# Attention scores rebuilt on half-array row tiles: key and query splitting, half-swapped key copies, score PSUM layout

A Trainium2 kernel in Tile, reviewed for correctness before it was run.

## The reference

~~~python
import math
import jax
import jax.numpy as jnp
from jax import lax
import numpy as np
D_MODEL = 1024
BATCH = 1
SEQ = 512
DEPTH = 2
N_MIXERS = 2
N_POOL_LAYERS = (DEPTH + 1) // 2
N_ATTN_LAYERS = DEPTH // 2
POOL_WINDOWS = (2, 4, 8, 16)
N_POOL_GROUPS = len(POOL_WINDOWS)
POOL_GC = D_MODEL // N_POOL_GROUPS
HEAD_DIM = 64
N_HEADS = D_MODEL // HEAD_DIM
N_KV_HEADS = 4
N_GROUPS = N_HEADS // N_KV_HEADS
WINDOW = 128
BLOCK = 128
QKV_DIM = (N_HEADS + 2 * N_KV_HEADS) * HEAD_DIM
D_FF = 2816
CONV_W = 3
RMS_EPS = 1e-6
kernel_name = "hybrid_pool_swa_sink_alibi_convffn"
def rms_norm(x, g):
    xf = x.astype(jnp.float32)
    y = xf * lax.rsqrt(jnp.mean(xf * xf, axis=-1, keepdims=True) + RMS_EPS)
    return (y * g.astype(jnp.float32)).astype(x.dtype)
def alibi_slopes(n_heads):
    h = jnp.arange(1, n_heads + 1, dtype=jnp.float32)
    return jnp.exp2(-8.0 / n_heads * h)
def pool_mixer(h, w, b, scale):
    B, S, D = h.shape
    hf = h.astype(jnp.float32)
    csum = jnp.cumsum(hf, axis=1)
    t1 = jnp.arange(1, S + 1)
    outs = []
    for gi, win in enumerate(POOL_WINDOWS):
        sl = slice(gi * POOL_GC, (gi + 1) * POOL_GC)
        c = csum[..., sl]
        lo = jnp.pad(c, ((0, 0), (win, 0), (0, 0)))[:, :S]
        count = jnp.minimum(t1, win).astype(jnp.float32)
        mean = (c - lo) / count[None, :, None]
        outs.append(mean - hf[..., sl])
    p = jnp.stack(outs, axis=2).astype(h.dtype)
    y = jnp.einsum('bsgc,gcd->bsgd', p, w) + b
    return y.reshape(B, S, D) * scale
def swa_sink_attention(h, w_qkv, b_qkv, sinks, w_o):
    B, S, _ = h.shape
    nb = S // BLOCK
    qkv = h @ w_qkv + b_qkv
    q = qkv[..., :N_HEADS * HEAD_DIM].reshape(B, nb, BLOCK, N_KV_HEADS, N_GROUPS, HEAD_DIM)
    k = qkv[..., N_HEADS * HEAD_DIM:(N_HEADS + N_KV_HEADS) * HEAD_DIM].reshape(B, S, N_KV_HEADS, HEAD_DIM)
    v = qkv[..., (N_HEADS + N_KV_HEADS) * HEAD_DIM:].reshape(B, S, N_KV_HEADS, HEAD_DIM)
    def band(t):
        tp = jnp.pad(t, ((0, 0), (BLOCK, 0), (0, 0), (0, 0)))[:, :S]
        prev = tp.reshape(B, nb, BLOCK, N_KV_HEADS, HEAD_DIM)
        cur = t.reshape(B, nb, BLOCK, N_KV_HEADS, HEAD_DIM)
        return jnp.concatenate([prev, cur], axis=2)
    kb, vb = band(k), band(v)
    scores = jnp.einsum('bnqkgd,bnskd->bnkgqs', q, kb).astype(jnp.float32) * (HEAD_DIM ** -0.5)
    qi = jnp.arange(BLOCK)[:, None]
    kj = jnp.arange(2 * BLOCK)[None, :]
    dist = qi + BLOCK - kj
    key_pos = jnp.arange(nb)[:, None] * BLOCK - BLOCK + jnp.arange(2 * BLOCK)[None, :]
    mask = ((dist >= 0) & (dist < WINDOW))[None] & (key_pos >= 0)[:, None, :]
    slopes = alibi_slopes(N_HEADS).reshape(N_KV_HEADS, N_GROUPS)
    bias = -slopes[:, :, None, None] * dist.astype(jnp.float32)[None, None]
    scores = jnp.where(mask[None, :, None, None], scores + bias, -jnp.inf)
    sink = sinks.astype(jnp.float32).reshape(N_KV_HEADS, N_GROUPS)[None, None, :, :, None, None]
    m = jnp.maximum(jnp.max(scores, axis=-1, keepdims=True), sink)
    p = jnp.exp(scores - m)
    denom = jnp.sum(p, axis=-1, keepdims=True) + jnp.exp(sink - m)
    probs = (p / denom).astype(v.dtype)
    o = jnp.einsum('bnkgqs,bnskd->bnqkgd', probs, vb).reshape(B, S, N_HEADS * HEAD_DIM)
    return o @ w_o
def conv_glu_ffn(h, w_in, conv_w, conv_b, w_out):
    u = h @ w_in
    c = lax.conv_general_dilated(
        u, conv_w[:, None, :].astype(u.dtype), window_strides=(1,),
        padding=[(CONV_W - 1, 0)], dimension_numbers=('NWC', 'WIO', 'NWC'),
        feature_group_count=2 * D_FF) + conv_b
    a, g = c[..., :D_FF], c[..., D_FF:]
    return (a * jax.nn.silu(g)) @ w_out
def setup_inputs(seed: int = 0) -> dict:
    key = jax.random.key(seed)
    ks = jax.random.split(key, 16)
    f32 = jnp.float32
    nrm = lambda k, shape, s: jax.random.normal(k, shape, f32) * s
    return {
        "x": nrm(ks[0], (BATCH, SEQ, D_MODEL), 1.0),
        "pool_w": nrm(ks[1], (N_POOL_LAYERS, N_POOL_GROUPS, POOL_GC, POOL_GC), POOL_GC ** -0.5),
        "pool_b": nrm(ks[2], (N_POOL_LAYERS, N_POOL_GROUPS, POOL_GC), 0.02),
        "pool_scale": 1.0 + nrm(ks[3], (N_POOL_LAYERS, D_MODEL), 0.05),
        "attn_w_qkv": nrm(ks[4], (N_ATTN_LAYERS, D_MODEL, QKV_DIM), D_MODEL ** -0.5),
        "attn_b_qkv": nrm(ks[5], (N_ATTN_LAYERS, QKV_DIM), 0.02),
        "attn_sinks": nrm(ks[6], (N_ATTN_LAYERS, N_HEADS), 0.5),
        "attn_w_o": nrm(ks[7], (N_ATTN_LAYERS, N_HEADS * HEAD_DIM, D_MODEL), (N_HEADS * HEAD_DIM) ** -0.5),
        "norm_mix": 1.0 + nrm(ks[8], (DEPTH, D_MODEL), 0.05),
        "norm_ffn": 1.0 + nrm(ks[9], (DEPTH, D_MODEL), 0.05),
        "ffn_w_in": nrm(ks[10], (DEPTH, D_MODEL, 2 * D_FF), D_MODEL ** -0.5),
        "ffn_conv_w": nrm(ks[11], (DEPTH, CONV_W, 2 * D_FF), CONV_W ** -0.5),
        "ffn_conv_b": nrm(ks[12], (DEPTH, 2 * D_FF), 0.02),
        "ffn_w_out": nrm(ks[13], (DEPTH, D_FF, D_MODEL), D_FF ** -0.5),
        "norm_f": 1.0 + nrm(ks[14], (D_MODEL,), 0.05),
    }
def reference(x, pool_w, pool_b, pool_scale, attn_w_qkv, attn_b_qkv, attn_sinks, attn_w_o,
              norm_mix, norm_ffn, ffn_w_in, ffn_conv_w, ffn_conv_b, ffn_w_out, norm_f):
    h = x
    for i in range(DEPTH):
        hn = rms_norm(h, norm_mix[i])
        j = i // N_MIXERS
        if i % N_MIXERS == 0:
            mix = pool_mixer(hn, pool_w[j], pool_b[j], pool_scale[j])
        else:
            mix = swa_sink_attention(hn, attn_w_qkv[j], attn_b_qkv[j], attn_sinks[j], attn_w_o[j])
        h = h + mix
        hn = rms_norm(h, norm_ffn[i])
        h = h + conv_glu_ffn(hn, ffn_w_in[i], ffn_conv_w[i], ffn_conv_b[i], ffn_w_out[i])
    return rms_norm(h, norm_f)
_drawn_inputs = setup_inputs
def setup_inputs(seed=0):
    import zlib
    import numpy as np
    out = dict(_drawn_inputs(seed))
    spreads = {}
    factors = {'pool_b': 2.841, 'attn_b_qkv': 4.116, 'attn_sinks': 3.635, 'ffn_conv_b': 3.384}
    for name, (base, spread) in spreads.items():
        noise = np.random.default_rng([zlib.crc32(name.encode()), seed]).standard_normal(out[name].shape)
        drawn = base * np.exp(spread * noise) if base else spread * noise
        out[name] = jnp.asarray(drawn.astype(out[name].dtype))
    for name, factor in factors.items():
        out[name] = (out[name] * factor).astype(out[name].dtype)
    return out
~~~

## The kernel before

This version passed the check below.

~~~python
from contextlib import ExitStack
import concourse.bass as bass
import concourse.tile as tile
from concourse import mybir
from concourse._compat import with_exitstack
from concourse.masks import make_identity
F32 = mybir.dt.float32
F32R = mybir.dt.float32r
I32 = mybir.dt.int32
AF = mybir.ActivationFunctionType
ALU = mybir.AluOpType
AX = mybir.AxisListType
P = 128
D = 1024
S = 512
NC = D // P
NT = S // P
WINDOWS = (2, 4, 8, 16)
BW = P + 16
FF = 2816
NF = FF // P
NFH = NF // 2
HD = 64
NH = 16
NKV = 4
EPS = 1e-6
MASKED = -1.0e32
V_PB = 0
V_PS = V_PB + NC
V_NM = V_PS + NC
V_NFF = V_NM + 2 * NC
V_NFIN = V_NFF + 2 * NC
V_BQKV = V_NFIN + NC
V_CW = V_BQKV + 12
V_CB = V_CW + 2 * 3 * 2 * NF
V_BV = V_CB + 2 * 2 * NF
V_SINK = V_BV + 256
NV = V_SINK + NH
@with_exitstack
def trunk(ctx: ExitStack, tc: tile.TileContext, x_tok, x_t, vecs, w_pool, w_kq, w_v, w_o, w_in, w_out, out_a, out_b):
    nc = tc.nc
    V, A, G, T = nc.vector, nc.scalar, nc.gpsimd, nc.tensor
    PSUM = bass.MemoryType.PSUM
    cst = ctx.enter_context(tc.tile_pool(name="cst", bufs=1))
    wp = ctx.enter_context(tc.tile_pool(name="wp", bufs=4))
    xp = ctx.enter_context(tc.tile_pool(name="xp", bufs=NC))
    sm = ctx.enter_context(tc.tile_pool(name="sm", bufs=2))
    def small(pool, n, words, dt=F32, **kw):
        return pool.tile([P, words], dt, **kw)[:, :n]
    pp = ctx.enter_context(tc.tile_pool(name="pp", bufs=1, space=PSUM))
    banks = [pp.tile([P, S], F32, name=f"bank{i}") for i in range(8)]
    rings = {}
    def bank(tag):
        rings[tag].append(rings[tag].pop(0))
        return banks[rings[tag][-1]]
    def mm3(ps, w, x, start, stop, **kw):
        (wh, wl), (xh, xl) = w, x
        T.matmul(ps, lhsT=wh, rhs=xh, start=start, stop=False, **kw)
        T.matmul(ps, lhsT=wh, rhs=xl, start=False, stop=False, **kw)
        T.matmul(ps, lhsT=wl, rhs=xh, start=False, stop=stop, **kw)
    def fetch(src, n, name):
        raw = wp.tile([P, 1024], F32, tag="raw", name=f"{name}_raw", bufs=3)
        nc.sync.dma_start(raw[:, :n], src)
        return raw
    def weights(src, n, name, eng=None, raw=None):
        raw = raw or fetch(src, n, name)
        h = wp.tile([P, 1024], F32R, tag="wh", name=f"{name}_h")
        l = wp.tile([P, 1024], F32R, tag="wl", name=f"{name}_l")
        A.activation(h[:, :n], raw[:, :n], AF.Copy)
        (eng or V).tensor_tensor(l[:, :n], raw[:, :n], h[:, :n].bitcast(F32), ALU.subtract)
        return h, l
    def part(w, k, m=P):
        return tuple(t[:, k * m : (k + 1) * m] for t in w)
    def in_weights(layer, j, s, eng=None, raw=None):
        return weights(w_in[layer, j, s], D, f"wi{layer}_{j}_{s}", eng, raw)
    def out_weights(layer, half, m):
        w = [
            weights(w_out[layer, half, m, :, a * P : b * P], (b - a) * P, f"wo{layer}_{half}_{m}_{a}")
            for a, b in ((0, 6), (6, NFH))
        ]
        return [part(w[k // 6], k % 6) for k in range(NFH)]
    def kept_weights(layer, half, m):
        res = []
        for a in range(0, NFH, 4):
            n = (min(a + 4, NFH) - a) * P
            raw = fetch(w_out[layer, half, m, :, a * P : a * P + n], n, f"wk{m}_{a}")
            h = xp.tile([P, S], F32R, tag="xh", name=f"wk{m}_{a}_h")
            l = xp.tile([P, S], F32R, tag="xl", name=f"wk{m}_{a}_l")
            A.activation(h[:, :n], raw[:, :n], AF.Copy)
            V.tensor_tensor(l[:, :n], raw[:, :n], h[:, :n].bitcast(F32), ALU.subtract)
            res += [part((h, l), k) for k in range(n // P)]
        return res
    eps = small(cst, 1, 32, name="eps")
    V.memset(eps, EPS)
    def load_root(x, name):
        A.activation(small(sm, 1, 32, tag="root", name=name), x, AF.Sqrt)
    load_root(eps, "root0")
    first = tc.tile_pool(name="first", bufs=1)
    fst = first.__enter__()
    xt = fst.tile([P, NT, D], F32, name="xt")
    for i in range(NT):
        nc.sync.dma_start(xt[:, i, :], x_tok[i * P : (i + 1) * P, :])
    vec = small(cst, NV, -(-NV // 64) * 64, name="vec")
    wpool_raw = [fst.tile([P, 1024], F32, name=f"wpool{g}_raw") for g in range(2)]
    for g in range(2):
        nc.sync.dma_start(wpool_raw[g], w_pool[:, g * 1024 : (g + 1) * 1024])
    nc.sync.dma_start(vec, vecs)
    h = [xp.tile([P, S], F32, tag="h", name=f"h{c}") for c in range(NC)]
    def col(i):
        return vec[:, i : i + 1]
    ident = cst.tile([P, P], F32, name="ident")
    make_identity(nc, ident)
    rc = small(fst, 16, 64, name="rc")
    for t in range(15):
        G.memset(rc[:, t : t + 1], 1.0 / (t + 1))
    band = fst.tile([P, 8, BW], F32, name="band")
    for edge in (True, False):
        for g, w in enumerate(WINDOWS):
            b = band[:, 4 * edge + g, :]
            G.memset(b, 1.0 / w)
            G.affine_select(b, b, [[1, BW]], ALU.is_ge, 0.0, base=0, channel_multiplier=-1)
            G.affine_select(b, b, [[-1, BW]], ALU.is_ge, 0.0, base=w - 1, channel_multiplier=1)
            G.affine_select(b, b, [[1, BW]], ALU.not_equal, 1.0 / w - 1.0, base=0, channel_multiplier=-1)
            if edge:
                f = b[:, : w - 1]
                G.affine_select(f, rc[:, : w - 1], [[1, w - 1]], ALU.is_ge, 0.0, base=0, channel_multiplier=-1)
                G.tensor_tensor(f, f, ident[:, : w - 1], ALU.subtract)
    ones = cst.tile([P, P], F32, name="ones")
    G.memset(ones, 1.0)
    def rsqrt_mean(dst, ssq, n, root=False):
        def tmp(k, dt=F32):
            return small(sm, n, 16, dt, tag=f"rs_{k}", name=f"rs_{k}", bufs=4)
        v = tmp("v")
        y = tmp("y")
        if root:
            A.activation(y, ssq, AF.Sqrt, bias=eps, scale=1.0 / D)
            V.tensor_scalar(v, ssq, -0.5 / D, -0.5 * EPS, ALU.mult, ALU.add)
            V.reciprocal(y, y)
        else:
            V.tensor_scalar(v, ssq, 1.0 / D, EPS, ALU.mult, ALU.add)
            sh = tmp("i", I32)
            V.tensor_scalar(sh, v.bitcast(I32), 1, None, ALU.logical_shift_right)
            V.tensor_scalar(y.bitcast(I32), sh, -1.0, float(0x5F3759DF), ALU.mult, ALU.add)
            V.tensor_scalar(v, v, -0.5, None, ALU.mult)
        t = tmp("t")
        steps = 1 if root else 3
        for it in range(steps):
            z = dst if it == steps - 1 else y
            if n == 1:
                V.scalar_tensor_tensor(t, y, y, v, ALU.mult, ALU.mult)
            else:
                V.tensor_tensor(t, y, y, ALU.mult)
                V.tensor_tensor(t, t, v, ALU.mult)
            V.scalar_tensor_tensor(z, t, 1.5, y, ALU.add, ALU.mult)
    class Norm:
        def __init__(self, name):
            self.name = name
            self.acc = None
        def square(self, c, lo, hi):
            sq = sm.tile([P, S], F32, tag="sq", name=f"{self.name}_sq{c}_{lo}")
            A.activation(sq[:, lo:hi], h[c][:, lo:hi], AF.Square)
            return sq
        def add(self, c, lo=0, hi=S, eng=G):
            if self.acc is None:
                self.acc = sm.tile([P, S], F32, tag="sqa", name=f"{self.name}_acc", bufs=1)
                A.activation(self.acc[:, lo:hi], h[c][:, lo:hi], AF.Square)
                return
            sq = self.square(c, lo, hi)
            eng.tensor_tensor(self.acc[:, lo:hi], self.acc[:, lo:hi], sq[:, lo:hi], ALU.add)
        def stats(self, ps, tiles=range(NT)):
            n = len(tiles)
            for i, j in enumerate(tiles):
                T.matmul(ps[:, 2 * i : 2 * i + 2], lhsT=self.acc[:, j * P : (j + 1) * P], rhs=ones[:, :2], start=True, stop=True)
            r = small(sm, NT, 32, tag="r", name=f"{self.name}_r")
            rsqrt_mean(r[:, :n], ps[:, : 2 * n].rearrange("p (a b) -> p a b", b=2)[:, :, 0], n)
            return r
        def spread(self, ps, r, tiles=range(NT)):
            dg = sm.tile([P, S], F32, tag="sq", name=f"{self.name}_d")
            for i, j in enumerate(tiles):
                sl = slice(j * P, (j + 1) * P)
                V.tensor_scalar(dg[:, sl], ident, r[:, i : i + 1], None, ALU.mult)
                T.matmul(ps[:, sl], lhsT=ones, rhs=dg[:, sl], start=True, stop=True)
            rb = sm.tile([P, S], F32, tag="rb", name=f"{self.name}_rb", bufs=1)
            lo, hi = tiles[0] * P, (tiles[-1] + 1) * P
            A.activation(rb[:, lo:hi], ps[:, lo:hi], AF.Copy)
            return rb
    def split_scaled(src, g, name):
        xh = xp.tile([P, S], F32R, tag="xh", name=f"{name}_h")
        xl = xp.tile([P, S], F32R, tag="xl", name=f"{name}_l")
        A.activation(xh, src, AF.Copy, scale=g)
        V.scalar_tensor_tensor(xl, src, g, xh.bitcast(F32), ALU.mult, ALU.subtract)
        return xh, xl
    def pool_mixer(norm, xs, ws):
        r0 = small(fst, NT, 32, name="r0")
        ss0 = small(fst, NT, 32, name="ss0")
        warm = small(fst, BW, 192, name="warm")
        V.memset(warm, 0.0)
        for i in range(12):
            T.matmul(banks[-1][:, :BW], lhsT=warm[:, :P], rhs=warm, start=True, stop=True)
        for i in range(NT):
            junk = fst.tile([P, D], F32, tag="junk", name=f"junk{i}")
            A.activation(junk, xt[:, i, :], AF.Square, accum_out=ss0[:, i : i + 1])
            rsqrt_mean(r0[:, i : i + 1], ss0[:, i : i + 1], 1, root=True)
            V.tensor_scalar(xt[:, i, :], xt[:, i, :], r0[:, i : i + 1], None, ALU.mult)
            n = min(BW, S - i * P)
            for c in range(NC):
                T.matmul(
                    banks[c][:, i * P : i * P + n],
                    lhsT=xt[:, i, c * P : (c + 1) * P],
                    rhs=band[:, (0 if i else 4) + c // 2, :n],
                    start=(i == 0),
                    stop=(i == NT - 1),
                    skip_group_check=True,
                )
        wpool = []
        for g in range(4):
            raw = wpool_raw[g // 2][:, (g % 2) * 512 : (g % 2 + 1) * 512]
            hh = fst.tile([P, 512], F32R, name=f"wpool{g}_h")
            ll = fst.tile([P, 512], F32R, name=f"wpool{g}_l")
            A.activation(hh, raw, AF.Copy)
            G.tensor_tensor(ll, raw, hh.bitcast(F32), ALU.subtract)
            wpool.append((hh, ll))
        pre = [(0, 1), (0, 0), (1, 1), (1, 0)]
        raws = [fetch(w_in[0, j, t], D, f"wi0_{j}_{t}") for j, t in pre[:3]] + [None]
        for c in range(NC):
            nc.sync.dma_start(h[c], x_t[:, c, :])
        pool_x = []
        for c in range(NC):
            pool_x.append(split_scaled(banks[c], col(V_NM + c), f"px{c}"))
            if c % 2:
                ws.append(in_weights(0, *pre[c // 2], G, raws[c // 2]))
        bs = small(cst, NC, 64, name="bs")
        V.tensor_tensor(bs, vec[:, V_PB : V_PB + NC], vec[:, V_PS : V_PS + NC], ALU.mult)
        for c in range(NC):
            A.activation(h[c], h[c], AF.Identity, bias=bs[:, c : c + 1])
            g = c // 2
            ps = bank("ps")
            for k in range(2):
                w = tuple(t[:, k * 256 + (c % 2) * P :][:, :P] for t in wpool[g])
                mm3(ps, w, pool_x[2 * g + k], k == 0, k == 1)
            V.scalar_tensor_tensor(h[c], ps, col(V_PS + c), h[c], ALU.mult, ALU.add)
            xs.append(split_scaled(h[c], col(V_NFF + c), f"f0x{c}"))
            norm.add(c)
    def conv_chunk(fp, layer, ps, rb, m, name):
        u = fp.tile([P, S], F32, tag="u", name=f"{name}_u", bufs=3)
        V.tensor_tensor(u, ps, rb, ALU.mult)
        cw = [col(V_CW + (layer * 3 + t) * 2 * NF + m) for t in range(3)]
        t = fp.tile([P, S], F32, tag="t", name=f"{name}_t", bufs=4)
        A.activation(t, u, AF.Identity, bias=col(V_CB + layer * 2 * NF + m), scale=cw[2])
        V.scalar_tensor_tensor(t[:, 1:], u[:, : S - 1], cw[1], t[:, 1:], ALU.mult, ALU.add)
        V.scalar_tensor_tensor(t[:, 2:], u[:, : S - 2], cw[0], t[:, 2:], ALU.mult, ALU.add)
        return t
    def mlp_in(fp, layer, half, xs, norm, rb, ws0=None):
        todo = [(j, s) for j in range(half * NFH, (half + 1) * NFH) for s in (1, 0)]
        groups = [[t] for t in todo] if rb is not None else [todo[:4]] + [[t] for t in todo[4:]]
        z, conv, pend, r = [], {}, [], None
        for group in groups:
            ws = ws0 or [in_weights(layer, j, s) for j, s in group]
            ws0 = None
            pss = [bank("ps") for j, s in group]
            for k in range(NC):
                for w, ps in zip(ws, pss):
                    mm3(ps, part(w, k), xs[k], k == 0, k == NC - 1)
            pend += zip(group, pss)
            if rb is None:
                if r is None:
                    r = norm.stats(bank("aux"))
                    continue
                rb = norm.spread(bank("aux"), r)
            for (j, s), ps in pend:
                conv[s] = conv_chunk(fp, layer, ps, rb, s * NF + j, f"c{layer}_{j}_{s}")
                if s == 1:
                    A.activation(conv[1], conv[1], AF.Silu)
                    continue
                zz = fp.tile([P, S], F32, tag="zz", name=f"zz{layer}_{j}")
                V.tensor_tensor(zz, conv[0], conv[1], ALU.mult)
                zh = fp.tile([P, S], F32R, tag="zh", name=f"zh{layer}_{j}", bufs=NFH + 2)
                zl = fp.tile([P, S], F32R, tag="zl", name=f"zl{layer}_{j}", bufs=NFH + 2)
                A.activation(zh, zz, AF.Copy)
                V.tensor_tensor(zl, zz, zh.bitcast(F32), ALU.subtract)
                z.append((zh, zl))
            pend = []
        return z, rb
    def mlp_out(layer, half, z, after):
        for m in range(NC):
            w = out_weights(layer, half, m)
            ps = bank("ps")
            for k in range(NFH):
                mm3(ps, w[k], z[k], k == 0, k == NFH - 1)
            V.tensor_tensor(h[m], ps, h[m], ALU.add)
            if after is not None:
                after(m)
    norm0, norm1, norm2, norm3 = (Norm(f"n{i}") for i in range(4))
    xs0, xs1, xs2 = [], [], []
    def after0(m):
        xs1.append(split_scaled(h[m], col(V_NM + NC + m), f"ax{m}"))
        norm1.add(m)
    rings.update(ps=[0, 1, 2, 3, 4, 5], aux=[6, 7])
    ws0 = []
    pool_mixer(norm0, xs0, ws0)
    first.__exit__(None, None, None)
    with tc.tile_pool(name="fp0", bufs=2) as fp:
        z, rb = mlp_in(fp, 0, 0, xs0, norm0, None, ws0)
        mlp_out(0, 0, z, None)
        z, rb = mlp_in(fp, 0, 1, xs0, None, rb)
        mlp_out(0, 1, z, after0)
    rings.update(t=[6, 7], s=[2, 3, 4], pj=[5, 0], av=[1])
    with tc.tile_pool(name="ap", bufs=2) as ap:
        dist = ap.tile([P, 2 * P], F32, name="dist", bufs=1)
        G.iota(dist, [[1, 2 * P]], base=-P, channel_multiplier=-1, allow_small_or_imprecise_dtypes=True)
        G.affine_select(dist, dist, [[-1, 2 * P]], ALU.is_ge, MASKED, base=P, channel_multiplier=1)
        G.affine_select(dist, dist, [[1, 2 * P]], ALU.is_gt, MASKED, base=0, channel_multiplier=-1)
        slopes = [2.0 ** (-8.0 / NH * (i + 1)) for i in range(NH)]
        qs = small(ap, NC, 32, name="qs", bufs=1)
        for i in range(NH):
            G.memset(qs[(i % 2) * HD : (i % 2 + 1) * HD, i // 2 : i // 2 + 1], HD**-0.5 / slopes[i])
        bqs = small(ap, NC, 32, name="bqs", bufs=1)
        V.tensor_tensor(bqs, vec[:, V_BQKV : V_BQKV + 8], qs, ALU.mult)
        vh = ap.tile([P, NT, 9 * HD], F32R, name="vh", bufs=1)
        vl = ap.tile([P, NT, 9 * HD], F32R, name="vl", bufs=1)
        for t in (vh, vl):
            G.memset(t.bitcast(F32), 0.0)
        nsink = small(ap, NH, 64, name="nsink", bufs=1)
        V.tensor_scalar(nsink, vec[:, V_SINK : V_SINK + NH], -1.0, None, ALU.mult)
        def proj(i, ps, ks=range(NC), w=None):
            w = w or weights(w_kq[i], D, f"kq{i}", G if i > 3 else V)
            for k in ks:
                mm3(ps, part(w, k), xs1[k], k == 0, k == NC - 1)
            return w
        kps = [bank("t") for c in range(2)]
        kw = [weights(w_kq[i], D, f"kq{i}") for i in range(2)]
        w0 = weights(w_kq[2], D, "kq2")
        wv = [weights(w_v[:, :1024], 1024, "wv0")]
        for k in range(NC):
            for c in range(2):
                proj(c, kps[c], [k], kw[c])
        r = norm1.stats(bank("av"))
        qps = bank("pj")
        proj(2, qps, w=w0)
        rb = norm1.spread(bank("s"), r)
        wv.append(weights(w_v[:, 1024:], 1024, "wv1"))
        vps = [bank("s") for a in range(2)]
        for j in range(NT):
            for k in range(NC):
                xk = tuple(t[:, j * P : (j + 1) * P] for t in xs1[k])
                wk = part(wv[k // 4], k % 4, 256)
                mm3(vps[j // 2][:, (j % 2) * 256 : (j % 2 + 1) * 256], xk, wk, k == 0, k == NC - 1)
        ku = []
        for c in range(2):
            u = ap.tile([P, S], F32, name=f"ku{c}", bufs=1)
            V.tensor_tensor(u, kps[c], rb, ALU.mult)
            V.tensor_scalar(u, u, col(V_BQKV + 8 + c), None, ALU.add)
            ku.append(u)
        def keys(n):
            src = slice((n % 2) * HD, (n % 2 + 1) * HD)
            dst = slice((1 - n % 2) * HD, (2 - n % 2) * HD)
            u = ku[n // 2]
            kh = ap.tile([P, S], F32R, tag="kh", name=f"kh{n}")
            kl = ap.tile([P, S], F32R, tag="kl", name=f"kl{n}")
            A.activation(kh[src], u[src], AF.Copy)
            V.tensor_tensor(kl[src], u[src], kh[src].bitcast(F32), ALU.subtract)
            A.activation(kh[dst], u[src], AF.Copy)
            V.tensor_copy(kl[dst], kl[src].bitcast(F32))
            return kh, kl
        def queries(c, ps):
            u = sm.tile([P, S], F32, tag="sq", name=f"q{c}_u")
            V.tensor_tensor(u, ps, rb, ALU.mult)
            A.activation(u, u, AF.Identity, scale=qs[:, c : c + 1], bias=bqs[:, c : c + 1])
            res = []
            for par in range(2):
                src = slice(par * HD, (par + 1) * HD)
                dst = slice((1 - par) * HD, (2 - par) * HD)
                t = ap.tile([P, S], F32R, tag="q", name=f"q{c}_{par}", bufs=8)
                A.activation(t[src], u[src], AF.Copy)
                V.tensor_tensor(t[dst], u[src], t[src].bitcast(F32), ALU.subtract)
                res.append(t)
            return res
        key = {0: keys(0)}
        q = {0: queries(0, qps)}
        qps = bank("pj")
        proj(3, qps)
        for j in range(NT):
            ps = vps[j // 2][:, (j % 2) * 256 : (j % 2 + 1) * 256]
            vv = ap.tile([P, 256], F32, tag="vv", name=f"vv{j}", bufs=1)
            V.scalar_tensor_tensor(vv, ps, r[:, j : j + 1], vec[:, V_BV : V_BV + 256], ALU.mult, ALU.add)
            dh, dl = (t[:, j, : 8 * HD].rearrange("p (n z d) -> p n z d", n=4, z=2)[:, :, 1, :] for t in (vh, vl))
            v4 = vv.rearrange("p (n d) -> p n d", n=4)
            A.activation(dh, v4, AF.Copy)
            V.tensor_tensor(dl, v4, dh.bitcast(F32), ALU.subtract)
        q[1] = queries(1, qps)
        oh = ap.tile([P, NC, S], F32R, name="oh", bufs=1)
        ol = ap.tile([P, NC, S], F32R, name="ol", bufs=1)
        wo_w, wo_ps = {}, {}
        def fill_q(c):
            st = {}
            for k in range(NC):
                if k == 0:
                    st["ps"] = bank("pj")
                    st["w"] = None
                st["w"] = proj(2 + c, st["ps"], [k], st["w"])
                if k == NC - 1:
                    q[c] = queries(c, st["ps"])
                yield
        def wo_steps(m, ks):
            for k in ks:
                mm3(wo_ps[m], part(wo_w[m], k), (oh[:, k, :], ol[:, k, :]), k == 0, k == NC - 1)
                yield
        def fill_wo(m, tag, ks):
            if m not in wo_w:
                wo_w[m] = weights(w_o[m], D, f"wo{m}", G if m < 4 else V)
                wo_ps[m] = bank(tag)
            yield from wo_steps(m, ks)
        def work():
            for c in range(2, NC):
                for _ in fill_q(c):
                    yield 0
            for m, ks in ((0, range(4)), (1, range(4)), (0, range(4, 6)), (1, range(4, 6))):
                yield 2 * ks.stop
                for _ in fill_wo(m, "pj", ks):
                    yield 2 * ks.stop
            for m in range(2, 4):
                yield NU
                for _ in fill_wo(m, "s", range(6)):
                    yield NU
        units = [(n, b) for n in range(NKV) for b in range(NT)]
        NU = len(units)
        todo = work()
        need, done = [0], [0]
        def fill(upto, have):
            while done[0] < upto and need[0] <= have:
                need[0] = next(todo, 100)
                done[0] += 1
        def scores(n, b):
            w = P if b == 0 else 2 * P
            neg = small(ap, 4, 32, tag="neg", name=f"neg{n}{b}", bufs=3)
            den = small(ap, 4, 16, tag="den", name=f"den{n}{b}", bufs=3)
            es = small(ap, 4, 16, tag="es", name=f"es{n}{b}", bufs=3)
            sink = nsink[:, 4 * n : 4 * n + 4]
            kk = max(b - 1, 0) * P
            sc = []
            for pr in range(2):
                ps = bank("s")
                st = ap.tile([P, 2, 2 * P], F32, tag="sc", name=f"sc{n}{b}{pr}", bufs=6)
                for par in range(2):
                    o = ps[:, par * 256 : par * 256 + 256]
                    qt = q[2 * n + pr][par][:, b * P : (b + 1) * P]
                    for x, kt in enumerate(key[n]):
                        T.matmul(o, lhsT=qt, rhs=kt[:, kk : kk + 256], start=x == 0, stop=x == 1)
                for par in range(2):
                    i = 2 * pr + par
                    V.tensor_tensor_reduce(
                        out=st[:, par, :w],
                        in0=ps[:, par * 256 : par * 256 + w],
                        in1=dist[:, 2 * P - w :],
                        scale=-slopes[4 * n + i],
                        scalar=sink[:, i : i + 1],
                        op0=ALU.add,
                        op1=ALU.min,
                        accum_out=neg[:, i : i + 1],
                    )
                sc.append(st)
            G.tensor_tensor(es, neg, sink, ALU.subtract)
            heads = [sc[i // 2][:, i % 2, :w] for i in range(4)]
            for i, t in enumerate(heads):
                A.activation(t, t, AF.Exp, bias=neg[:, i : i + 1], scale=-1.0, accum_out=den[:, i : i + 1])
            A.activation(es, es, AF.Exp)
            V.tensor_tensor(den, den, es, ALU.add)
            V.reciprocal(den, den)
            for i, t in enumerate(heads):
                G.tensor_scalar(t, t, den[:, i : i + 1], 1.0, ALU.mult, ALU.mult)
            return sc
        def transposed(n, b, sc):
            pt = []
            for kb in range(1 if b == 0 else 2):
                ps = bank("t")
                for i in range(4):
                    T.transpose(ps[:, i * P : (i + 1) * P], sc[i // 2][:, i % 2, kb * P : (kb + 1) * P], ident)
                th = ap.tile([P, S], F32R, tag="th", name=f"th{n}{b}{kb}")
                tl = ap.tile([P, S], F32R, tag="tl", name=f"tl{n}{b}{kb}")
                A.activation(th, ps, AF.Copy)
                V.tensor_tensor(tl, ps, th.bitcast(F32), ALU.subtract)
                pt.append((th, tl))
            return pt
        def weighted(n, b, pt):
            ps = bank("av")[:, : 2 * P]
            steps = [(kb, par) for kb in range(len(pt)) for par in range(2)]
            for i, (kb, par) in enumerate(steps):
                j = b - len(pt) + 1 + kb
                c0 = (2 * n + 1) * HD - par * HD
                vw = tuple(t[:, j, c0 : c0 + P] for t in (vh, vl))
                px = tuple(t.rearrange("p (a z q) -> p a z q", a=2, z=2)[:, :, par, :] for t in pt[kb])
                mm3(ps, vw, px, i == 0, i == len(steps) - 1)
            p2 = ps.rearrange("p (a q) -> p a q", a=2)
            dh, dl = (t[:, 2 * n : 2 * n + 2, b * P : (b + 1) * P] for t in (oh, ol))
            A.activation(dh, p2, AF.Copy)
            V.tensor_tensor(dl, p2, dh.bitcast(F32), ALU.subtract)
        RATE = 4
        sc, pt = {}, {}
        for i in range(NU + 3):
            base = i * RATE
            have = max(i - 3, 0) if i < NU else NU
            if i < NU:
                n, b = units[i]
                if b == 0:
                    fill(2 * n * NC, 0)
                sc[i] = scores(n, b)
                if b == 2 and n + 1 < NKV:
                    key[n + 1] = keys(n + 1)
            fill(base + 2 * RATE / 3, have)
            if 0 <= i - 3 < NU:
                weighted(*units[i - 3], pt.pop(i - 3))
                have += 1
            if 0 <= i - 2 < NU:
                pt[i - 2] = transposed(*units[i - 2], sc.pop(i - 2))
            fill(base + RATE, have)
        fill(1000, NU)
        for m in range(NC):
            for _ in fill_wo(m, "t", range(6, NC) if m in wo_w else range(NC)):
                pass
            V.tensor_tensor(h[m], wo_ps[m], h[m], ALU.add)
            xs2.append(split_scaled(h[m], col(V_NFF + NC + m), f"f1x{m}"))
            norm2.add(m)
    HS = S // 2
    with tc.tile_pool(name="fp1", bufs=2) as fp:
        rings.update(ps=[5, 0, 1, 2, 3, 4], aux=[6, 7])
        z, rb = mlp_in(fp, 1, 0, xs2, norm2, None)
        mlp_out(1, 0, z, None)
        z, rb = mlp_in(fp, 1, 1, xs2, None, rb)
        rings.update(y=[6, 7], aux=[4, 5])
        tok = [[banks[2 * j + a] for a in range(2)] for j in range(2)]
        hg = [fp.tile([P, S], F32, tag="hg", name=f"hg{m}", bufs=NC) for m in range(NC)]
        def chunk(m, w, lo, hi):
            ps = bank("y")[:, lo:hi]
            for k in range(NFH):
                mm3(ps, w[k], tuple(t[:, lo:hi] for t in z[k]), k == 0, k == NFH - 1)
            V.tensor_tensor(h[m][:, lo:hi], ps, h[m][:, lo:hi], ALU.add)
            if hi == HS or m < NC - 1:
                scale_chunk(m, lo, hi)
        def scale_chunk(m, lo, hi):
            A.activation(hg[m][:, lo:hi], h[m][:, lo:hi], AF.Copy, scale=col(V_NFIN + m))
        def turn(m):
            for j in range(2):
                o = tok[j][m // 4][:, (m % 4) * P : (m % 4 + 1) * P]
                T.transpose(o, hg[m][:, HS + j * P : HS + (j + 1) * P], ident)
        NB = NC - 3
        for m in range(NB):
            chunk(m, out_weights(1, 1, m), 0, S)
            norm3.add(m)
            if m:
                turn(m - 1)
            else:
                load_root(norm3.acc[:, :1], "root1")
        w = {m: (kept_weights if m == NB else out_weights)(1, 1, m) for m in range(NB, NC)}
        for m in range(NB, NC):
            chunk(m, w[m], 0, HS)
            norm3.add(m, 0, HS)
            if m == NB:
                turn(NB - 1)
        for m in range(NB, NC):
            chunk(m, w[m], HS, S)
            if m == NB:
                ra = norm3.stats(bank("aux"), range(2))
            elif m == NB + 1:
                rb = norm3.spread(bank("aux"), ra, range(2))
                turn(NB)
                for c in range(NC):
                    o = fp.tile([P, HS], F32, tag="o", name=f"o{c}", bufs=4)
                    G.tensor_tensor(o, hg[c][:, :HS], rb[:, :HS], ALU.mult)
                    nc.sync.dma_start(out_a[c], o)
            if m < NC - 1:
                norm3.add(m, HS, S, V)
        turn(NC - 2)
        sq = norm3.square(NC - 1, HS, S)
        scale_chunk(NC - 1, HS, S)
        ps = bank("aux")
        for x, t in enumerate((norm3.acc, sq)):
            for j in range(2):
                T.matmul(
                    ps[:, 2 * j : 2 * j + 2],
                    lhsT=t[:, HS + j * P : HS + (j + 1) * P],
                    rhs=ones[:, :2],
                    start=x == 0 and j == 0,
                    stop=x == 1,
                    skip_group_check=True,
                )
        turn(NC - 1)
        r = small(sm, NT, 32, tag="r", name="n3b_r")
        for j in range(2):
            rsqrt_mean(r[:, j : j + 1], ps[:, 2 * j : 2 * j + 1], 1, root=True)
        for j in range(2):
            for a in range(2):
                o = fp.tile([P, S], F32, tag="ob", name=f"ob{j}{a}", bufs=4)
                if a:
                    A.activation(o, tok[j][a], AF.Copy, scale=r[:, j : j + 1])
                else:
                    V.tensor_scalar(o, tok[j][a], r[:, j : j + 1], None, ALU.mult)
                nc.sync.dma_start(out_b[j * P : (j + 1) * P, a * S : (a + 1) * S], o)
def kernel(**inputs):
    import numpy as np
    import concourse.bacc as bacc
    from concourse.bass_utils import run_bass_kernel_spmd
    a = {k: np.asarray(v) for k, v in inputs.items()}
    def cols(v):
        v = v.reshape(-1, v.shape[-1] // P, P)
        return v.transpose(2, 0, 1).reshape(P, -1)
    b_qkv = a["attn_b_qkv"][0]
    vecs = np.concatenate(
        [
            cols(a["pool_b"].reshape(1, D)),
            cols(a["pool_scale"]),
            cols(a["norm_mix"]),
            cols(a["norm_ffn"]),
            cols(a["norm_f"].reshape(1, D)),
            cols(b_qkv.reshape(1, -1)),
            cols(a["ffn_conv_w"].reshape(6, 2 * FF)),
            cols(a["ffn_conv_b"]),
            np.broadcast_to(b_qkv[None, -256:], (P, 256)),
            np.broadcast_to(a["attn_sinks"], (P, NH)),
        ],
        axis=1,
    )
    def tiles(w, k, m):
        n = w.shape[1] // m
        return w.reshape(k, P, n, m).transpose(2, 1, 0, 3).reshape(n, P, k * m)
    x = a["x"][0]
    w_qkv = a["attn_w_qkv"][0]
    kq = tiles(w_qkv[:, :1280], NC, P)
    w_in = np.stack([tiles(w, NC, P).reshape(2, NF, P, D).transpose(1, 0, 2, 3) for w in a["ffn_w_in"]])
    w_out = np.stack([np.stack([tiles(w[i * FF // 2 : (i + 1) * FF // 2], NFH, P) for i in range(2)]) for w in a["ffn_w_out"]])
    arrays = {
        "x_tok": x,
        "x_t": x.reshape(S, NC, P).transpose(2, 1, 0),
        "vecs": vecs,
        "w_pool": a["pool_w"][0].reshape(4, 2, P, 256).transpose(2, 0, 1, 3).reshape(P, 2048),
        "w_kq": np.concatenate([kq[8:], kq[:8]]),
        "w_v": tiles(w_qkv[:, 1280:], NC, 256)[0],
        "w_o": tiles(a["attn_w_o"][0], NC, P),
        "w_in": w_in,
        "w_out": w_out,
    }
    arrays = {k: np.ascontiguousarray(v) for k, v in arrays.items()}
    nc = bacc.Bacc("TRN2", target_bir_lowering=False, num_devices=1)
    args = [nc.dram_tensor(k, v.shape, mybir.dt.from_np(v.dtype), kind="ExternalInput").ap() for k, v in arrays.items()]
    out_a = nc.dram_tensor("out_a", (NC, P, S // 2), F32, kind="ExternalOutput").ap()
    out_b = nc.dram_tensor("out_b", (S // 2, D), F32, kind="ExternalOutput").ap()
    with tile.TileContext(nc) as tc:
        trunk(tc, *args, out_a, out_b)
    r = run_bass_kernel_spmd(nc, [arrays], core_ids=[0])
    a, b = (np.asarray(r.results[0][k]) for k in ("out_a", "out_b"))
    return np.concatenate([a.reshape(D, S // 2).T, b], axis=0).reshape(1, S, D)
~~~

## The change

The score product is moved from full 128-row contractions over stacked high and low halves to 64-row contractions, so that the two heads of a query chunk can run side by side in the two row halves of the PE array. Queries and keys are split once into float32r high and low tiles over all 128 partitions, and the score is formed from three terms: high-high, low-high and high-low. A key head that sits in the other half from its query is supplied by a half-swapped copy, made by SBUF-to-SBUF DMA on the sync queue. Each head parity gets its own PSUM bank, so that concurrent row tiles never write the same bank.

~~~diff
--- before.py
+++ after.py
@@ -350,32 +350,29 @@
             u = ap.tile([P, S], F32, name=f"ku{c}", bufs=1)
             V.tensor_tensor(u, kps[c], rb, ALU.mult)
             V.tensor_scalar(u, u, col(V_BQKV + 8 + c), None, ALU.add)
             ku.append(u)
-        def keys(n):
-            src = slice((n % 2) * HD, (n % 2 + 1) * HD)
-            dst = slice((1 - n % 2) * HD, (2 - n % 2) * HD)
-            u = ku[n // 2]
-            kh = ap.tile([P, S], F32R, tag="kh", name=f"kh{n}")
-            kl = ap.tile([P, S], F32R, tag="kl", name=f"kl{n}")
-            A.activation(kh[src], u[src], AF.Copy)
-            V.tensor_tensor(kl[src], u[src], kh[src].bitcast(F32), ALU.subtract)
-            A.activation(kh[dst], u[src], AF.Copy)
-            V.tensor_copy(kl[dst], kl[src].bitcast(F32))
-            return kh, kl
+        def keys(c):
+            res = []
+            kh = ap.tile([P, S], F32R, tag="kh", name=f"kh{c}")
+            kl = ap.tile([P, S], F32R, tag="kl", name=f"kl{c}")
+            A.activation(kh, ku[c], AF.Copy)
+            V.tensor_tensor(kl, ku[c], kh.bitcast(F32), ALU.subtract)
+            for t, tag in ((kh, "ksh"), (kl, "ksl")):
+                x = ap.tile([P, S], F32R, tag=tag, name=f"{tag}{c}")
+                for a in range(2):
+                    nc.sync.dma_start(x[a * HD : (a + 1) * HD], t[(1 - a) * HD : (2 - a) * HD])
+                res.append((t, x))
+            return res
         def queries(c, ps):
             u = sm.tile([P, S], F32, tag="sq", name=f"q{c}_u")
             V.tensor_tensor(u, ps, rb, ALU.mult)
             A.activation(u, u, AF.Identity, scale=qs[:, c : c + 1], bias=bqs[:, c : c + 1])
-            res = []
-            for par in range(2):
-                src = slice(par * HD, (par + 1) * HD)
-                dst = slice((1 - par) * HD, (2 - par) * HD)
-                t = ap.tile([P, S], F32R, tag="q", name=f"q{c}_{par}", bufs=8)
-                A.activation(t[src], u[src], AF.Copy)
-                V.tensor_tensor(t[dst], u[src], t[src].bitcast(F32), ALU.subtract)
-                res.append(t)
-            return res
+            th = ap.tile([P, S], F32R, tag="qh", name=f"q{c}_h", bufs=4)
+            tl = ap.tile([P, S], F32R, tag="ql", name=f"q{c}_l", bufs=4)
+            A.activation(th, u, AF.Copy)
+            V.tensor_tensor(tl, u, th.bitcast(F32), ALU.subtract)
+            return th, tl
         key = {0: keys(0)}
         q = {0: queries(0, qps)}
         qps = bank("pj")
         proj(3, qps)
@@ -437,21 +434,28 @@
             es = small(ap, 4, 16, tag="es", name=f"es{n}{b}", bufs=3)
             sink = nsink[:, 4 * n : 4 * n + 4]
             kk = max(b - 1, 0) * P
             sc = []
+            ps = [bank("s") for par in range(2)]
             for pr in range(2):
-                ps = bank("s")
+                for x, (y, z) in enumerate(((0, 0), (1, 0), (0, 1))):
+                    for par in range(2):
+                        rows = slice(par * HD, (par + 1) * HD)
+                        T.matmul(
+                            ps[par][:, pr * 256 : pr * 256 + 256],
+                            lhsT=q[2 * n + pr][y][rows, b * P : (b + 1) * P],
+                            rhs=key[n // 2][z][(par + n) % 2][rows, kk : kk + 256],
+                            start=pr == 0 and x == 0,
+                            stop=x == 2,
+                            skip_group_check=True,
+                        )
+            for pr in range(2):
                 st = ap.tile([P, 2, 2 * P], F32, tag="sc", name=f"sc{n}{b}{pr}", bufs=6)
-                for par in range(2):
-                    o = ps[:, par * 256 : par * 256 + 256]
-                    qt = q[2 * n + pr][par][:, b * P : (b + 1) * P]
-                    for x, kt in enumerate(key[n]):
-                        T.matmul(o, lhsT=qt, rhs=kt[:, kk : kk + 256], start=x == 0, stop=x == 1)
                 for par in range(2):
                     i = 2 * pr + par
                     V.tensor_tensor_reduce(
                         out=st[:, par, :w],
-                        in0=ps[:, par * 256 : par * 256 + w],
+                        in0=ps[par][:, pr * 256 : pr * 256 + w],
                         in1=dist[:, 2 * P - w :],
                         scale=-slopes[4 * n + i],
                         scalar=sink[:, i : i + 1],
                         op0=ALU.add,
@@ -503,10 +507,10 @@
                 n, b = units[i]
                 if b == 0:
                     fill(2 * n * NC, 0)
                 sc[i] = scores(n, b)
-                if b == 2 and n + 1 < NKV:
-                    key[n + 1] = keys(n + 1)
+                if b == 0 and n == 0:
+                    key[1] = keys(1)
             fill(base + 2 * RATE / 3, have)
             if 0 <= i - 3 < NU:
                 weighted(*units[i - 3], pt.pop(i - 3))
                 have += 1
~~~

## The check

The check is the build for the chip, then a run in the instruction-level simulator with its race detector on. The run must end, and the outputs must be finite and agree with the reference within bounds. The ways it can end:

A. it passes
B. a data race: two accesses to the same memory (SBUF, PSUM or DRAM) that nothing orders, a PSUM bank conflict among them
C. a semaphore race: a wait that different increments can meet, or an increment or clear that is not ordered with a wait and can change what the wait sees
D. deadlock or hang: instructions wait on each other for ever, whether the build finds the cycle, the simulator stops, or the run times out
E. NaN or inf turns up in an output or on the way
F. wrong values: finite, but they differ from the reference by more than the check allows
G. a read of memory that was never written or still holds another tile's data, or an access out of bounds
H. the build refuses the kernel: no space, an operand or instruction that the hardware rules do not allow, or a check of the builder such as low-precision accumulation
I. the chip stops the program with an error

## The review, before the run

**The new DMAs (highest risk).** `keys(c)` issues `nc.sync.dma_start(x[a * HD : (a + 1) * HD], t[(1 - a) * HD : (2 - a) * HD])`. Here `x` is `ap.tile([P, S], F32R, ...)`, and `t` is `kh` or `kl`, also F32R.

The Trainium skill's page "DMA: Bandwidth & Descriptors" says that a float32r source is read as float32. A float32r destination therefore always counts as a cast, casts belong to the GpSimd queue alone, and the build enforces this. The sync queue is a hardware-descriptor queue, so this is a casting DMA on a queue that may not cast.

Every other transfer in the kernel has F32 on both sides: `raw`, `xt`, `h`, `vec`, `wpool_raw`, `o`. The version that passed therefore says nothing in favour of this form. Neither side has `.bitcast(F32)`.

**SBUF space (second, independent).** Bytes per partition while `ap` is open:
- `cst`: 4,224.
- `wp`: 3×4096 + 8×4096 = 45,056.
- `xp`: 24×2048 = 49,152.
- `sm`: 9,728. The outer pools come to 108,160.
- `ap` before the change, 103,680 in all:
  - `vh`/`vl` 18,432 and `oh`/`ol` 32,768
  - `q` 16,384 and `sc` 12,288
  - `kh`/`kl` 8,192 and `th`/`tl` 8,192
  - `ku` 4,096, with about 3.3 KB of small tiles

The old total is 211,840. The Trainium skill's page "SBUF — State Buffer" gives about 208 KiB usable, which is 212,992, so only about 1.1 KB was free.

The change swaps `q` (8 slots) for `qh`/`ql` (4+4), which is neutral. It adds `ksh` and `ksl` at the pool's `bufs=2`, which is 4×2048 = 8,192. The new total is 220,032, about 7 KB over. Nothing else in `ap` shrinks.

**Half selection.** `x` half `a` holds `t` half `1-a`. Key head `n` sits in half `n % 2`, and index `(par + n) % 2` picks the plain tile when that equals `par`, otherwise the swapped one. Correct for all four combinations.

**Score terms.** `((0, 0), (1, 0), (0, 1))` gives qh·kh, ql·kh and qh·kl. The dropped ql·kl is second order, and `mm3` already drops the same term elsewhere. Safe.

**PSUM flags.** In each bank only `pr == 0 and x == 0` starts. That clears the bank's bits over all four quadrants. The `pr == 1` columns 256–511 then find clear bits and overwrite, and the later terms add. `stop` at `x == 2` does not disturb this. `pool_mixer` already relies on one start with later columns finding clear bits. Safe.

**Row tiles and banks.** Parity 0 (rows 0–63) writes only `ps[0]`, and parity 1 (rows 64–127) only `ps[1]`. The ring `s=[2, 3, 4]` hands out (2,3), (4,2), (3,4). Reuse of a bank waits on the `tensor_tensor_reduce` reads of its previous unit, and same-bank PE and Vector accesses are serialised. Safe.

**Read columns.** `in0=ps[par][:, pr * 256 : pr * 256 + w]` matches the write layout. `kk + 256` is at most 512. Safe.

**Slots over trips.** `kh`, `kl`, `ksh` and `ksl` each get two tiles for two slots, so nothing is evicted. `qh`/`ql` hold four chunks. `fill(2 * n * NC, 0)` completes chunks up to 2n+1 before unit n, and chunk c+4 reuses chunk c after its last score. No cycle.

**Key lifetime.** `key[1]` is made after unit (0,0) and first used at n=2. Safe.

**Uninitialised reads.** Both halves of `x` are written, and the matmuls wait on those DMAs. Safe.

**Residual doubt.** These are the kernel's first float32r matmuls with 64 rows starting at partition 64. Start partition 64 is a legal row-tile position, and the output still covers 128 columns of the array.

The least trusted place is the float32r `nc.sync.dma_start` in `keys`, with the extra `ksh`/`ksl` slots close behind. Both would stop the build before anything runs.

Chances: A 8%, B 1%, C 0.5%, D 1%, E 0.5%, F 1.5%, G 1%, H 86%, I 0.5%.

Forecast: H.

## The result

The version was refused by the build.

~~~text
ValueError: only gpsimd can initiate dmas that cast (dtypes that differ, or float32r to float32r), but attempted to cast in_=AP(tensor=Tile(name='kh0_3293', shape=VecI64([128, 512]), dtype=dt.float32r, base_partition=0, manual_sbuf_range=None, manual_base_name=None, donated_from=None), offset=32768, ap=[[512, 64], [1, 512]], const_val=None, runtime_checks=(), dep_tracking_offset=None) to out=AP(tensor=Tile(name='ksh0_3297', shape=VecI64([128, 512]), dtype=dt.float32r, base_partition=0, manual_sbuf_range=None, manual_base_name=None, donated_from=None), offset=0, ap=[[512, 64], [1, 512]], const_val=None, runtime_checks=(), dep_tracking_offset=None)
  line 651, in kernel: trunk(tc, *args, out_a, out_b)
  line 375, in trunk: key = {0: keys(0)}
  line 363, in keys: nc.sync.dma_start(x[a * HD : (a + 1) * HD], t[(1 - a) * HD : (2 - a) * HD])
~~~

## The repair

A later version passed the same check. Against the failing version:

~~~diff
--- before.py
+++ after.py
@@ -347,7 +347,7 @@
                 mm3(vps[j // 2][:, (j % 2) * 256 : (j % 2 + 1) * 256], xk, wk, k == 0, k == NC - 1)
         ku = []
         for c in range(2):
-            u = ap.tile([P, S], F32, name=f"ku{c}", bufs=1)
+            u = ap.tile([P, S], F32, tag=("th", "tl")[c], name=f"ku{c}")
             V.tensor_tensor(u, kps[c], rb, ALU.mult)
             V.tensor_scalar(u, u, col(V_BQKV + 8 + c), None, ALU.add)
             ku.append(u)
@@ -360,15 +360,15 @@
             for t, tag in ((kh, "ksh"), (kl, "ksl")):
                 x = ap.tile([P, S], F32R, tag=tag, name=f"{tag}{c}")
                 for a in range(2):
-                    nc.sync.dma_start(x[a * HD : (a + 1) * HD], t[(1 - a) * HD : (2 - a) * HD])
+                    nc.sync.dma_start(x[a * HD : (a + 1) * HD].bitcast(F32), t[(1 - a) * HD : (2 - a) * HD].bitcast(F32))
                 res.append((t, x))
             return res
         def queries(c, ps):
             u = sm.tile([P, S], F32, tag="sq", name=f"q{c}_u")
             V.tensor_tensor(u, ps, rb, ALU.mult)
             A.activation(u, u, AF.Identity, scale=qs[:, c : c + 1], bias=bqs[:, c : c + 1])
-            th = ap.tile([P, S], F32R, tag="qh", name=f"q{c}_h", bufs=4)
-            tl = ap.tile([P, S], F32R, tag="ql", name=f"q{c}_l", bufs=4)
+            th = ap.tile([P, S], F32R, tag="qh", name=f"q{c}_h", bufs=3)
+            tl = ap.tile([P, S], F32R, tag="ql", name=f"q{c}_l", bufs=3)
             A.activation(th, u, AF.Copy)
             V.tensor_tensor(tl, u, th.bitcast(F32), ALU.subtract)
             return th, tl
~~~

## Which parts matter

Each of these was run through the same check:

- only the part of the repair at lines 350 to 350 (from `u = ap.tile([P, S], F32, name=f"ku{c}", bufs=1)`) of the failing version: was refused by the build, as before
- only the part of the repair at lines 363 to 363 (from `nc.sync.dma_start(x[a * HD : (a + 1) * HD], t[(1 - a) * HD : (2 - a) *`) of the failing version: was refused by the build ("ValueError: Not enough space for pool "ap" with 109.25 kb per partition, max_allocated=0 in MemoryType.SB. There was 102.21875 kb per partition left /   Pool allocated at kernel.py:308 /   line 651, in kernel: trunk(tc, *args, out_a, out_b)")
- only the part of the repair at lines 370 to 371 (from `th = ap.tile([P, S], F32R, tag="qh", name=f"q{c}_h", bufs=4)`) of the failing version: was refused by the build, as before
- the repair without its part at lines 350 to 350 (from `u = ap.tile([P, S], F32, name=f"ku{c}", bufs=1)`) of the failing version: was refused by the build ("ValueError: Not enough space for pool "ap" with 105.25 kb per partition, max_allocated=0 in MemoryType.SB. There was 102.21875 kb per partition left /   Pool allocated at kernel.py:308 /   line 651, in kernel: trunk(tc, *args, out_a, out_b)")
- the repair without its part at lines 363 to 363 (from `nc.sync.dma_start(x[a * HD : (a + 1) * HD], t[(1 - a) * HD : (2 - a) *`) of the failing version: was refused by the build, as before
- the repair without its part at lines 370 to 371 (from `th = ap.tile([P, S], F32R, tag="qh", name=f"q{c}_h", bufs=4)`) of the failing version: was refused by the build ("ValueError: Not enough space for pool "ap" with 105.25 kb per partition, max_allocated=0 in MemoryType.SB. There was 102.21875 kb per partition left /   Pool allocated at kernel.py:308 /   line 651, in kernel: trunk(tc, *args, out_a, out_b)")

## Why

**The fault the build reports.** `keys(c)` makes its half-swapped copies with `nc.sync.dma_start(x[a * HD : (a + 1) * HD], t[(1 - a) * HD : (2 - a) * HD])`. Source `t` and destination `x` are both `F32R` tiles. The message names the rule: only gpsimd may start a DMA that casts, "dtypes that differ, or float32r to float32r". Equal dtypes do not help here, because a float32r source is read as float32 and the float32r destination then counts as a conversion.

The refused transfer is the first one reached. `key = {0: keys(0)}` enters the loop with `(kh, "ksh")`. At `a = 0` the source is rows 64–127, offset 64 × 512 = 32768, and the destination starts at offset 0. Both offsets stand in the message.

**A second fault behind it.** With only the DMA line repaired, the build refuses for space: pool "ap" wants 109.25 kb and 102.21875 kb is left.
- The change adds `ksh` and `ksl`, two slots each of 512 × 4 = 2048 bytes, which is 8 kb.
- The exchange of eight `q` slots for four `qh` and four `ql` is neutral.
- By subtraction `ap` was 101.25 kb before the change, which fitted with just under 1 kb to spare.

**What the repair does.**
- The `.bitcast(F32)` on both sides makes the transfer a float32-to-float32 copy. This cures the first fault: the values were already written as float32r by `A.activation(kh, ku[c], AF.Copy)` and the subtraction, so only bytes have to move.
- Placing `ku0` and `ku1` in the tags `th` and `tl` removes two bufs=1 slots, 4 kb. Their last readers are the calls `keys(0)` and `keys(1)`. The second comes in the loop's trip 0, before `transposed` writes its first `th` and `tl` tiles in trip 2.
- Three slots instead of four for `qh` and `ql` removes another 4 kb. Three suffice: chunk 3 is finished by the 16th filling step, which comes after `scores` of unit 3, the last reader of chunk 0. Chunks 5 and 7 likewise follow units 7 and 11.

109.25 − 4 − 4 = 101.25 kb fits.

**What the part runs decide.** Every part is necessary. Without the DMA part the first refusal returns. Without either space part the pool wants 105.25 kb against 102.21875 kb. Either space part alone leaves the cast refusal.

No part of the repair touches the score matmuls, their PSUM flags or the half selection. The repaired version passes with those lines unchanged, so they had nothing to do with the refusal.

**Not settled.** Issuing these DMAs from `nc.gpsimd` would meet the wording of the first message, but was not run and would leave the space shortage. No run shows whether other ways of saving 7.03 kb would serve.

## On a chip

The build stops the kernel, so this version never reaches a chip. The Trainium skill's page "DMA: Bandwidth & Descriptors" gives casting during DMA to the GpSimd queue alone, so the rule reflects a stated limit of the other queues, but nothing shown says what a sync-queue DMA would do with float32r on both sides. The space shortage is measured against what the allocator has left, and no run shows what exceeding it would do.

## The review in hindsight

The forecast was right, and it named both refusals. The deciding step was reading the dtype on each side of the new DMA: "A float32r destination therefore always counts as a cast", followed by the check that every other transfer in the kernel has F32 on both sides. That check kept the success of the earlier version from counting as evidence for the new form.

The slot count held as well. Its `ap` figures, 103,680 + 8,192 = 111,872 bytes, are exactly the tool's 109.25 kb. Its overrun of "about 7 KB" compares with 7.03 kb by the message's figures.

One small inexactness: "only about 1.1 KB was free" before the change. From the tool's 102.21875 kb (104,672 bytes) the margin was 992 bytes. The review's outer pools plus that remainder come to 212,832, which is 160 bytes short of its limit of 212,992. This changes nothing in the verdict.

Of the places it closed as safe, the half selection, the score terms and the PSUM flags are unchanged in the version that later passed. So are the 64-row tiles at partition 64, which it left as a residual doubt. The slots of `qh` and `ql`, which it also closed as safe, were cut from four to three, for space.

## What to carry to other kernels

When a change adds an on-chip DMA copy, read the dtype of both operands and the issuing queue. Float32r on both sides still counts as a cast and is refused outside gpsimd; viewing both sides as float32 passed here, where the source tiles already held float32r values. When it adds tile tags, multiply new tags by `bufs` and bytes per partition and compare with the margin left. A build stops at its first refusal, so a second one can wait behind it and must be counted separately.
